# A change to a kernel

A Trainium2 kernel in raw Bass. Each change is traced through the code before it is run; then its result is given, and at the end why.

## The inputs

From the reference program:

~~~python
D_MODEL = 1024
BATCH = 1
SEQ = 256
DEPTH = 2
GRID_W = 64
CTX_LEN = 256
N_MIXERS = 4
Q_BLOCK = 128
ROPE_THETA = 10000.0
NORM_EPS = 1e-6
CONV_WIDTH = 31
CONV_PAD = CONV_WIDTH // 2
GQA_HEADS = 16
GQA_KV_HEADS = 4
GQA_GROUP = GQA_HEADS // GQA_KV_HEADS
GQA_HEAD_DIM = D_MODEL // GQA_HEADS
POOL_WINDOWS = (2, 4, 8, 16)
POOL_GROUP = D_MODEL // len(POOL_WINDOWS)
MLA_HEADS = 16
MLA_NOPE = 64
MLA_ROPE = 32
MLA_V = 64
MLA_QK = MLA_NOPE + MLA_ROPE
MLA_Q_LORA = 768
MLA_KV_LORA = 256
D_FF = 4 * D_MODEL
N_CONV = (DEPTH + 3) // N_MIXERS
N_GQA = (DEPTH + 2) // N_MIXERS
N_POOL = (DEPTH + 1) // N_MIXERS
N_MLA = DEPTH // N_MIXERS
MEM_LEN = 256
EPS = 1e-6
N_NORMS = 8
D_FF_2 = 2816
RW_HEADS = 8
RW_HEAD_DIM = 64
RW_WIDTH = RW_HEADS * RW_HEAD_DIM
RW_DECAY_RANK = 64
RW_AAA_RANK = 64
RW_GATE_RANK = 128
RW_LN_EPS = 64e-5
RW_SIZES = (RW_WIDTH, RW_WIDTH, RW_WIDTH, RW_DECAY_RANK, RW_AAA_RANK, RW_GATE_RANK)
RT_HEADS = 4
RT_KEY_DIM = 128
RT_VAL_DIM = 128
def setup_inputs(seed=0):
    out = dict(first_inputs(seed))
    for name, value in second_inputs(seed + 1).items():
        if name != "x":
            out[name + "_2"] = value
    return out
def setup_inputs(seed=0):
    import zlib
    import numpy as np
    out = dict(_drawn_inputs(seed))
    spreads = {}
    factors = {'conv_b_dw': 3.282,
     'conv_ln_b': 5.32,
     'gqa_q_norm': 8.0,
     'gqa_k_norm': 8.0,
     'rw_ln_g_2': 4.845,
     'rw_ln_b_2': 4.373,
     'rt_gn_g_2': 3.887,
     'rt_gn_b_2': 3.958,
     'dsa_q_norm_g_2': 6.167,
     'dsa_kv_norm_g_2': 8.0,
     'sc_conv_b_2': 48.675}
    for name, (base, spread) in spreads.items():
        noise = np.random.default_rng([zlib.crc32(name.encode()), seed]).standard_normal(out[name].shape)
        drawn = base * np.exp(spread * noise) if base else spread * noise
        out[name] = __import__('jax').numpy.asarray(drawn.astype(out[name].dtype))
    for name, factor in factors.items():
        out[name] = (out[name] * factor).astype(out[name].dtype)
    return out
~~~

## The kernel

This version passes the check below. Parts that the changes do not touch are left out, as marked.

~~~python
from contextlib import ExitStack, contextmanager
import numpy as np
import concourse.bass as bass
from concourse import mybir
F32 = mybir.dt.float32
F32R = mybir.dt.float32r
ACT = mybir.ActivationFunctionType
ALU = mybir.AluOpType
AX = mybir.AxisListType.X
P = 128
T = 256
D = 1024
KT = D // P
RING = 4
WHOLE = 3
HALVES = 3
# ... lines 17 to 25 left out
GROUP_PANELS = 2 * KT
# ... lines 27 to 29 left out
MOD_PAIRS = -(-(5 * GROUP_PANELS - PW1_PANELS) // 2)
GATE_TAPS, LOWER_TAPS = 10, 5
SHARED_TAPS = 12
CONV_TILES = 6
DIAGS = 8
SEG = T + 2 * PAD
RW_C = 64
RW_LEVELS = 6
TOPK = 64
NEG = -1.0e30
TAKEN = -3.0e38
EPS = 1e-6
VECTORS = (
    [("c", 16), ("b_mod", 96), ("norm1", 16), ("norm2", 16), ("dw", TAPS * KT), ("dw_b", KT), ("ln_g", KT),
# ... lines 44 to 53 stand in the diff
        at[name] = (n, width)
        n += width
    return at, n
# ... lines 57 to 64 stand in the diff
FIRST = first_stream()
NATIVE_AT = [n for n, kind in enumerate(FIRST) if kind == "m"]
SPLIT_AT = [n for n, kind in enumerate(FIRST) if kind == "s"]
MLP0 = []
for quarter in range(4):
    MLP0 += [("up", t) for t in range(8 * quarter + (quarter > 0), min(8 * quarter + 9, 32))]
    MLP0 += [("down", 8 * quarter + j) for j in range(8)]
def constant_arrays():
# ... lines 73 to 78 stand in the diff
        for i in range(P):
            first = i % (2 * half) < half
            m[i + half if first else i - half, i] = -1.0 if first else 1.0
        return m
    c["gqa_rot"], c["rt_rot"] = rotation(16), rotation(64)
    pos = np.arange(T)
    inv = (f(10000.0) ** (-np.arange(16, dtype=f) / f(16))).astype(f)
    ang = np.zeros((64, T), f)
    for i in range(64):
        where = (pos // 64 if i < 32 else pos % 64).astype(f)
        ang[i] = where * inv[i % 16]
    ang = np.concatenate([ang, ang])
    c["gqa_cos"] = np.concatenate([np.ones((P, T), f), np.cos(ang)], 1)
    c["gqa_sin"] = np.concatenate([np.zeros((P, T), f), np.sin(ang)], 1)
    inv = (f(10000.0) ** (-np.arange(64, dtype=f) / f(64))).astype(f)
    ang = (pos.astype(f)[None, :] * inv[:, None]).astype(f)
    ang = np.concatenate([ang, ang])
# ... lines 96 to 108 left out
    c["rw_level"] = np.concatenate(levels, 1)
    s = np.arange(T)
    c["causal"] = np.concatenate([np.where(s[None, :P] <= p[:, None], 0.0, NEG),
                                  np.where(s[None, :] <= P + p[:, None], 0.0, NEG)], 1)
    c["eps"] = np.tile(np.array([EPS, 64e-5, 0.0, 1.0]), (P, 1))
    return np.ascontiguousarray(np.concatenate([c[n].astype(f) for n, _ in CONSTS], 1))
def k_panels(w):
    n = w.shape[1] // P
    return w.reshape(KT, P, n, P).transpose(2, 1, 0, 3).reshape(n, P, D)
def group_panels(w):
    n = w.shape[1] // (4 * CHUNK)
    return w.reshape(KT, P, n, 2, D).transpose(2, 0, 3, 1, 4).reshape(-1, P, D)
def head_columns():
    heads = [8 * n + 4 * x + i for n in range(2) for i in range(4) for x in range(2)]
    return np.concatenate([np.arange(64 * h, 64 * h + 64) for h in heads])
def row_panels(w):
    return w.reshape(-1, P, D)
def weight_stream(a):
# ... lines 127 to 133 stand in the diff
        add(next(mod if kind == "m" else split))
    w_up, w_down = k_panels(a["w_ff1"][0]), a["w_ff2"][0].reshape(4, D, D)
    w_down = np.concatenate([k_panels(w_down[q]) for q in range(4)])
    for kind, n in MLP0:
        add((w_up if kind == "up" else w_down)[n])
    def mlp(layer):
        up, down = k_panels(a["w_ff1"][layer]), row_panels(a["w_ff2"][layer])
        add(up[0:1], np.stack([up[1:], down[:-1]], 1), down[-1:])
    qkv = a["gqa_w_qkv"][0]
    add(k_panels(qkv[:, 1024:1280]))
    add(k_panels(qkv[:, head_columns()]), qkv[:, 1280:1536].reshape(2, 4, P, 256).transpose(0, 2, 1, 3).reshape(2, P, D))
    add(k_panels(a["gqa_w_o"][0][head_columns()]))
    mlp(1)
    def ffn(layer, which):
        gate, up = (k_panels(a[n][layer, which]) for n in ("ffn_w_gate_2", "ffn_w_up_2"))
        down = row_panels(a["ffn_w_down_2"][layer, which])
        add(gate[0:1], up[0:1], np.stack([gate[1:], up[1:], down[:-1]], 1), down[-1:])
    def memory(layer):
        return np.concatenate([k_panels(a["xa_wk_2"][layer]), k_panels(a["xa_wv_2"][layer])])
# ... lines 153 to 192 left out
    return np.ascontiguousarray(np.concatenate([v[n] for n, _ in VECTORS], 1))
# ... lines 194 to 199 left out
        self.key, self.eng, self.plan, self.n = key, eng, plan, 0
    def step(self, ins, name=None):
        self.n += 1
        if name is not None:
            self.plan[self.key, name] = self.n
    def base(self, name):
        self.plan[self.key, name] = self.n
# ... lines 207 to 212 left out
def build(nc, const, vec, xs, mem, weights, out, plan):
    with ExitStack() as ctx:
        def sb(name, *shape, dt=F32):
            return ctx.enter_context(nc.sbuf_tensor(name, [P, *shape], dt))
        def sem(name):
            return ctx.enter_context(nc.semaphore(name))
# ... lines 219 to 229 left out
        MOD = sb("MOD", 96, 2)
        GS = sb("GS", 4, KT, 2)
        small = sb("small", 64)
        ROOTS = small[:, 48:52]
        with ExitStack() as convolution:
            HID = convolution.enter_context(nc.sbuf_tensor("HID", [P, 11, 2, 2 * T], F32R))
            CH = convolution.enter_context(nc.sbuf_tensor("CH", [P, 2, KT, 2 * T], F32R))
        arena = sb("arena", 22528)
        ps = ctx.enter_context(nc.psum_tensor("ps", [P, 8, 512], F32))
        full = [sem(f"panel_full{s}") for s in range(RING)]
        natives_done = sem("natives_done")
        lowers_ready = sem("lowers_ready")
        uppers_ready = sem("uppers_ready")
        splits_used = sem("splits_used")
        x_restored = sem("x_restored")
        pe_done, act_done, dve_done, pool_done = (sem(f"{k}_done") for k in ("pe", "act", "dve", "pool"))
        sems = {"pe": pe_done, "act": act_done, "dve": dve_done, "pool": pool_done, "native": natives_done,
                "split": splits_used}
        def at(key, name):
            return plan.get((key, name), 1)
# ... lines 250 to 253 left out
        def c(name):
            start, width = CON_AT[name]
            return con[:, start:start + width]
        def v(name, i=0, n=1):
            start, _ = VEC_AT[name]
            return vecs[:, start + i:start + i + n]
        def area(at, *shape):
            n = int(np.prod(shape))
            assert at + n <= 22528, (at, shape)
            ap = arena[:, at:at + n]
            if len(shape) == 2:
                ap = ap.rearrange("p (a b) -> p a b", a=shape[0])
            if len(shape) == 3:
                ap = ap.rearrange("p (a b c) -> p a b c", a=shape[0], b=shape[1])
            return ap
# ... lines 269 to 279 left out
        ident, ones, blk = c("ident"), c("ones"), c("blk")
        eps6, eps_rw = c("eps")[:, 0:1], c("eps")[:, 1:2]
        LAT = slice(T, 2 * T)
        ACC = lambda k: ps[:, 4 + k // 2, (k % 2) * T:(k % 2 + 1) * T]
        U = area(0, KT, 2, SEG)
        CV = area(4608, KT, 2 * T)
        SG = area(8704, 2, 2 * T)
        ROWS = area(9728, 2, CHUNK)
        SCP = area(19456, KT, 32)
        chunk = CH[:, :, :, :].rearrange("p a k t -> p (a k t)")
        UC = chunk[:, 0:4 * 2 * SEG].rearrange("p (j a g t) -> p j a g t", j=2, a=2, g=2)
        DIAG = chunk[:, 2560:2560 + DIAGS * 2 * P].rearrange("p (n a c) -> p n a c", n=DIAGS, a=2)
# ... lines 292 to 297 stand in the diff
        SGT, SUT = area(1024, 2, T), area(1536, 2, T)
        KQ = area(0, 8, 2 * T)
        GV = area(4096, 4, 2 * P)
        GO = area(5120, KT, T)
        SQ = area(7168, 2, 2 * T)
        ROT = area(8192, 2, 2 * T)
        KQR = area(9216, 2, 2 * T)
        QR, QS, QN = area(10240, 32), area(10272, 32), area(10304, 32)
        KQ_BANK = (0, 1, 4, 5, 0, 1)
# ... lines 307 to 339 left out
        CHUNKS = (slice(0, 64), slice(64, P))
# ... lines 341 to 366 left out
        def _(sp):
            sp.dma_start(vecs[:, :], vec).then_inc(inputs_in[1], 16)
            sp.dma_start(con[:, 0:CON_HEAD], const[:, 0:CON_HEAD]).then_inc(inputs_in[0], 16)
            total = plan.get(("panel", "total"), RING)
            for n in range(total):
                if n >= RING:
                    native, split = freed(n - RING)
                    if native:
                        sp.wait_ge(natives_done, native)
# ... lines 376 to 383 left out
        def _(pe):
# ... lines 385 to 387 left out
            def panel(i=None, back=0):
                n = NATIVE_AT[natives[0]] if natives[0] < len(NATIVE_AT) else panels[0]
                panels[0] += 1
                natives[0] += 1
                slot, value = n % RING, 16 * (n // RING + 1)
                pe.wait_ge(full[slot], value if i is None else 16 * (TURN // RING) * i + value)
                return ring[:, slot, :]
            def used(ins, name=None):
                ins.then_inc(natives_done, 1)
                if name is not None:
                    plan["native", name] = natives[0]
# ... lines 399 to 407 left out
            def column_sums(bank, src, tiles, name, what=ones, wait=None):
# ... lines 409 to 413 left out
            splits = [0]
            def split_panel(i=None):
                slot = splits[0] % HALVES
                panels[0] += 1
                splits[0] += 1
                pe.wait_ge(lowers_ready, splits[0] if i is None else splits[0] + i * TURN)
                return WS[:, slot, 0, :], WS[:, slot, 1, :]
# ... lines 421 to 424 left out
            def first_two(dsts, starts, tag, halves=lambda half, k: HS2[:, half, k, :], sums=False):
                ws = split_panel(), split_panel()
                for k in range(KT):
                    cut = slice(k * P, (k + 1) * P)
                    pe.wait_ge(act_done, at("act", f"{tag}_u{k}"))
                    for dst, w, start in zip(dsts, ws, starts):
                        pe.matmul(dst, w[0][:, cut], halves(0, k), start=(start and k == 0), stop=False, skip_group_check=True)
                        pe.matmul(dst, w[1][:, cut], halves(0, k), start=False, stop=False, skip_group_check=True)
                for k in range(KT):
                    if sums and k in (0, 5):
                        pe.wait_ge(dve_done, at("dve", f"{tag}_f{k // 5}"))
                        for j in (0, 1) if k == 0 else (4, 5):
                            ins = pe.matmul(ps[:, 2, 0:T], ones, H[:, j, LAT], start=(j == 0), stop=(j == 5), skip_group_check=True)
                        if k == 5:
                            s.step(ins.then_inc(pe_done, 1), tag + "_sum")
                    pe.wait_ge(dve_done, at("dve", f"{tag}_l{k}"))
                    for dst, w in zip(dsts, ws):
                        ins = pe.matmul(dst, w[0][:, k * P:(k + 1) * P], halves(1, k), start=False, stop=(k == KT - 1),
                                        skip_group_check=True)
                        if k == KT - 1:
                            ins.then_inc(splits_used, 1)
# ... lines 446 to 448 left out
            def split_tile(dst, name, first=True, halves=lambda half, k: HS2[:, half, k, :]):
# ... lines 450 to 453 left out
                ins.then_inc(splits_used, 1)
                plan["split", name] = splits[0]
            def hidden_loop(tag, tiles, kinds):
# ... lines 457 to 461 left out
                def up(t, i=None):
# ... lines 463 to 465 left out
                    for q in range(kinds):
# ... lines 467 to 470 left out
                        ins.then_inc(splits_used, 1)
                def down(t, i=None):
# ... lines 473 to 480 left out
                    ins.then_inc(splits_used, 1)
                n = looped(tiles, per)
                if kinds == 1:
                    first_two((ps[:, 0, 0:T], ps[:, 1, 0:T]), (True, True), tag)
                else:
                    first_two((ps[:, 0, 0:T], ps[:, 0, T:2 * T]), (True, False), tag, sums=True)
                    up(1)
                plan["split", tag + ".up1"] = splits[0]
# ... lines 489 to 493 left out
                        down(1 + b, i)
                turns(n, splits)
                for t in range(2 + n * body, tiles):
                    up(t)
                    plan["split", tag + ".last_up"] = splits[0]
                    down(t - 1)
                down(tiles - 1)
                plan["split", tag + ".last"] = splits[0]
# ... lines 502 to 508 stand in the diff
                for x in range(2):
                    rows = slice(32 * (2 * right + x), 32 * (2 * right + x) + 32)
                    ins = pe.matmul(ps[rows, MOD_BANK[g], :], SCP[:, k, :], w[:, x * CHUNK:(x + 1) * CHUNK], start=(k == 0),
                                    stop=(k == KT - 1), skip_group_check=True)
                used(ins, f"mod{g}")
            def mod_turned(g):
                pe.wait_ge(act_done, at("act", f"mod_row{g}"))
                pick = ident.rearrange("p (c x) -> p c x", c=4)[:, :, 0:2]
                for m in range(4):
                    dst = ps[:, 7, 32 * g + 8 * m:32 * g + 8 * m + 8].rearrange("p (c x) -> p c x", c=4)
                    ins = pe.matmul(dst, ROWS[:, g % 2, m * P:(m + 1) * P], pick, start=True, stop=True)
                s.step(ins.then_inc(pe_done, 1), f"mod_turned{g}")
            def folded_sums(tag, t0=0):
                for k in (0, KT - 2, KT - 1):
                    pe.wait_ge(*(after("act", f"{tag}sq{k}") if k else after("dve", f"{tag}_fold")))
                    ins = pe.matmul(ps[:, 2, 0:2 * T - t0], ones, H[:, k, t0:2 * T], start=(k == 0), stop=(k == KT - 1),
                                    skip_group_check=True)
# ... lines 526 to 540 stand in the diff
                for g, q in rest[first:last]:
                    mod_panel(g, q)
            plan["panel", "pw1"], plan["split", "pw1"] = panels[0], splits[0]
# ... lines 544 to 553 stand in the diff
                for q in range(2):
                    split_tile(ps[:, 2 * (j % 2) + q, :], f"pw1_{j}_{q}", True, conv_halves)
                    if (j, q) == (5, 1):
                        mod_turned(1)
                    n = 2 * j + q - 1
                    mod_panels(MODS_AT[n], MODS_AT[n + 1])
            taps = matrix_taps()
            def diagonal_tap(n):
# ... lines 562 to 567 left out
                x = [UC[:, j - CONV_TILES, half, :, tap:tap + T] for half in range(2)]
# ... lines 569 to 573 left out
            order = [*range(CONV_TILES - 2), CONV_TILES + 1, CONV_TILES - 2, CONV_TILES - 1, CONV_TILES]
# ... lines 575 to 618 left out
            def key_sum(u):
                pe.wait_ge(act_done, at("act", f"kq_sq{u}"))
                pe.wait_ge(act_done, at("act", "n2rms"))
                s.step(pe.matmul(ps[:, 2 + u % 2, :], blk, SQ[:, u % 2, :], start=True, stop=True).then_inc(pe_done, 1), f"kq_sum{u}")
            def query_sums(u):
                pe.wait_ge(act_done, at("act", f"kq_sq{u}"))
                pe.wait_ge(act_done, at("act", "kq_rms0"))
                pick = blk.rearrange("p (x c) -> p x c", x=2)[:, :, 0]
# ... lines 627 to 631 left out
            def kq_rotated(w):
# ... lines 633 to 635 left out
                s.step(pe.matmul(ps[:, 6 + w % 2, :], c("gqa_rot"), KQ[:, w, :], start=True, stop=True).then_inc(pe_done, 1), f"kq_rot{w}")
# ... lines 637 to 644 left out
            def value_rows(n):
# ... lines 646 to 654 left out
                ins.then_inc(splits_used, 1)
# ... lines 656 to 712 left out
            def paired_attention():
                n = len(GQA_PAIRS)
                for p in range(n + 3):
                    if p < n:
# ... lines 717 to 722 left out
                        for x in range(2):
                            rows = slice(64 * x, 64 * x + 64)
# ... lines 725 to 737 left out
                    if w >= 0:
# ... lines 739 to 742 left out
                        for l in range(4):
                            for x in range(2):
                                head = 2 * (j // 4) + x
# ... lines 746 to 776 left out
            def out_tiles(tag, wait):
                order = [*range(4, KT), *range(4)]
                for j in range(KT):
# ... lines 780 to 782 left out
                    if j >= WHOLE:
# ... lines 784 to 787 left out
                        ins.then_inc(splits_used, 1)
# ... lines 789 to 817 left out
            def split_rows(bank, n, name):
# ... lines 819 to 827 left out
                ins.then_inc(splits_used, 1)
# ... lines 829 to 889 left out
            def rotated(u):
# ... lines 891 to 894 left out
                s.step(pe.matmul(ps[:, 2 + u % 2, :], c("rt_rot"), RQK[:, u, :], start=True, stop=True).then_inc(pe_done, 1), f"rt_rot{u}")
# ... lines 896 to 952 left out
            for q in range(2):
                pe.wait_ge(dve_done, at("dve", "rw_kk2"))
                s.step(pe.matmul(ps[:, 6 + q, :], blk, EX[:, q * 512:(q + 1) * 512], start=True, stop=True).then_inc(pe_done, 1), f"rw_kksum{q}")
            pe.wait_ge(act_done, at("act", "rw_sig"))
            memory_pair("x0", 1, 2)
            for q in range(2):
                pe.wait_ge(act_done, at("act", "rw_g"))
                pe.wait_ge(dve_done, at("dve", "rw_rk"))
                s.step(pe.matmul(ps[:, 4 + q, :], blk, LW[:, q * 512:(q + 1) * 512], start=True, stop=True).then_inc(pe_done, 1), f"rw_bon{q}")
# ... lines 962 to 979 left out
            for t in range(2):
                for m in range(4):
                    for y, keys in enumerate((BF, KF)):
                        for x, ch in ((0, 0), (1, 1), (0, 1), (1, 0)):
                            rows, at_t = CHUNKS[x], t * P + 64 * ch
# ... lines 985 to 1032 left out
            def y_states(ch):
                t, a = ch // 2, 64 * (ch % 2)
                for m in range(4):
                    for x in range(2):
                        rows = slice(64 * x, 64 * x + 64)
# ... lines 1038 to 1131 left out
            s.step(pe.matmul(ps[:, 3, 0:T], ones, SQD[:, 2, :], start=True, stop=True).then_inc(pe_done, 1), "ds_kvsum")
# ... lines 1133 to 1209 left out
        def _(act):
# ... lines 1211 to 1220 left out
            def rms(tag, width, n, eps=eps6):
                act.wait_ge(pe_done, at("pe", tag + "sum"))
                s.step(act.activation(RS[:, 0, 0:width], ps[:, 2, 0:width], ACT.Sqrt, bias=eps, scale=1.0 / n).then_inc(act_done, 1),
                       tag + "rms")
            def mod_norm(tag, layer, which, segs, wait, last, shift=True, square=True, before=None):
# ... lines 1226 to 1231 left out
                for k in range(KT if shift else 0):
                    for g in segs:
                        act.wait_ge(dve_done, at("dve", f"{tag}g{k}_{g}"))
                        m = layer * 48 + 24 * which + k
                        ins = act.activation(H[:, k, g * T:(g + 1) * T], H[:, k, g * T:(g + 1) * T], ACT.Identity,
                                             bias=MOD[:, m, g:g + 1])
                        s.step(ins.then_inc(act_done, 1), f"{tag}h{k}" if g == segs[-1] else None)
            def upper(tag, n, i=None):
                split = at("split", tag) + n
                panel = SPLIT_AT[split] if split < len(SPLIT_AT) else at("panel", tag) + n
                value = 16 * (panel // RING + 1)
                act.wait_ge(full[panel % RING], value if i is None else value + i * 16 * (TURN // RING))
                if i is not None or split >= HALVES:
                    used = split - HALVES + 1
                    act.wait_ge(splits_used, used if i is None else used + i * TURN)
                act.copy(WS[:, split % HALVES, 0, :], ring[:, panel % RING, :]).then_inc(uppers_ready, 1)
# ... lines 1248 to 1253 left out
            def input_uppers(tag, src, wait, free, bias=None):
                if free:
                    act.wait_ge(splits_used, at("split", free))
# ... lines 1257 to 1263 left out
            def hidden_act(tag, tiles, kinds, func, nxt=None):
# ... lines 1265 to 1269 left out
                def step_(t, i=None):
                    if kinds == 1:
                        used = q0 + after_up(t, kinds) + 1
                        act.wait_ge(splits_used, used if i is None else used + i * TURN)
# ... lines 1274 to 1291 left out
                    for b in range(body):
                        step_(2 + b, i)
                for t in range(2 + n * body, tiles):
                    if nxt and kinds == 2 and t == tiles - 1:
                        upper(nxt, 0)
                    step_(t)
                if kinds == 2:
                    act.activation(small[:, 1:2], eps6, ACT.Sqrt)
                if nxt:
# ... lines 1301 to 1307 stand in the diff
            act.wait_ge(pool_done, at("pool", "silu_pad"))
            s.step(act.activation(SCP[:, :, 0:2], v("c", 0, 16).rearrange("p (k g) -> p k g", g=2), ACT.Silu).then_inc(act_done, 1), "silu_c")
# ... lines 1310 to 1321 stand in the diff
                                          scale=GS[:, 0, k, g:g + 1]).then_inc(act_done, 1), f"pw1_u{k}")
            upper("pw1", 2)
            act.dma_start(con[:, CON_HEAD:CON_N], const[:, CON_HEAD:CON_N]).then_inc(inputs_in[4], 16)
            for j in range(KT):
                uppers("pw1", 2 * j + 3, min(2 * j + 5, 2 * KT))
                act.wait_ge(splits_used, at("split", f"pw1_{j}_1"))
                if j >= 2:
                    act.wait_ge(dve_done, at("dve", f"glu{j - 2}"))
                s.step(act.activation(SG[:, j % 2, :], ps[:, 2 * (j % 2) + 1, :], ACT.Sigmoid).then_inc(act_done, 1), f"sig{j}")
                if j == 4:
                    mod_row(1)
            taps = matrix_taps()
            def diagonals(first, last):
                for n in range(first, last):
# ... lines 1336 to 1338 left out
                    for half in range(2):
                        w = DWS[:, half, tap * KT + j:tap * KT + j + 1].bitcast(F32)
                        s.step(act.activation(DIAG[:, n % DIAGS, half, :], ident, ACT.Identity, scale=w).then_inc(act_done, 1), f"diag{n}")
            s.step(act.copy(DWS[:, 0, :], v("dw", 0, TAPS * KT)).then_inc(act_done, 1), "dw_u")
            for j in range(CONV_TILES, KT):
                act.wait_ge(dve_done, at("dve", f"glu{j}"))
                s.step(act.copy(UC[:, j - CONV_TILES, 0, :, :], U[:, j, :, :]).then_inc(act_done, 1), f"high{j}")
# ... lines 1346 to 1353 left out
            for j in range(CONV_TILES + 1, KT):
                act.wait_ge(pe_done, at("pe", f"tap{len(taps) - 1}"))
                s.step(act.activation(CV[:, j, :], ps[:, 4 + j - CONV_TILES, :], ACT.Identity, bias=v("dw_b", j)).then_inc(act_done, 1), f"conv{j}")
# ... lines 1357 to 1359 left out
            s.step(act.activation(RS[:, 0, :], ps[:, 2, :], ACT.Sqrt, bias=eps6, scale=1.0 / D).then_inc(act_done, 1), "ln_rms")
            act.activation(small[:, 1:2], eps6, ACT.Silu)
            upper("pw2", 2)
            for k in range(KT):
                act.wait_ge(dve_done, at("dve", f"ln_n{k}"))
                s.step(act.activation(H[:, k, :], CV[:, k, :], ACT.Silu, bias=v("ln_b", k), scale=v("ln_g", k)).then_inc(act_done, 1),
                       f"ln_h{k}")
                act.wait_ge(act_done, s.n)
                s.step(act.copy(CH[:, 0, k, :], H[:, k, :]).then_inc(act_done, 1), f"pw2_u{k}")
# ... lines 1369 to 1379 left out
            for k in range(KT):
                for g in range(2):
                    part = slice(g * T, (g + 1) * T)
                    act.wait_ge(dve_done, at("dve", f"n1g{k}_{g}"))
                    s.step(act.activation(CH[:, 0, k, part], H[:, k, part], ACT.Identity, bias=mlp_shift(0, g)(k)).then_inc(act_done, 1),
# ... lines 1385 to 1388 left out
            for p, (kind, t) in enumerate(MLP0):
                if kind == "up":
                    act.wait_ge(splits_used, at("split", "mlp0") + max(p + 1, 2))
# ... lines 1392 to 1403 left out
            for k in range(KT):
                for g in range(2):
                    part = slice(g * T, (g + 1) * T)
                    act.wait_ge(dve_done, at("dve", f"n2g{k}_{g}"))
                    s.step(act.activation(CH[:, 0, k, part], H[:, k, part], ACT.Identity, bias=MOD[:, 48 + k, g:g + 1]).then_inc(act_done, 1),
                           f"gqa_u{k}")
            def kq_rms(u):
                act.wait_ge(pe_done, at("pe", f"kq_sum{u}"))
                s.step(act.activation(KQR[:, u % 2, :], ps[:, 2 + u % 2, :], ACT.Sqrt, bias=eps6, scale=1.0 / 64).then_inc(act_done, 1),
# ... lines 1413 to 1418 left out
            for u in range(UNITS):
                if u >= KEYS:
                    upper("gqa", 2 * u + 1)
                act.wait_ge(splits_used, at("split", f"kq{u}"))
# ... lines 1423 to 1439 left out
            s.step(act.activation(QR, ps[:, 2, 0:32], ACT.Sqrt, bias=eps6, scale=1.0 / 64).then_inc(act_done, 1), "q_rms")
            act.wait_ge(splits_used, at("split", "gv"))
            for q in range(2):
                s.step(act.copy(GV[:, 2 * q:2 * q + 2, :], ps[:, 4 + q, :].rearrange("p (t c) -> p t c", t=2)).then_inc(act_done, 1), "gv")
            act.wait_ge(pe_done, at("pe", "memsum"))
            s.step(act.activation(RS[:, 0, 0:T], ps[:, 3, 0:T], ACT.Sqrt, bias=eps6, scale=1.0 / D).then_inc(act_done, 1), "memrms")
# ... lines 1446 to 1457 left out
            def pt(tag, units, w):
# ... lines 1459 to 1462 left out
                s.step(act.copy(PT[:, w % 2, 0:L], ps[:, 4 + w % 2, 0:L]).then_inc(act_done, 1), f"{tag}_pt{w}")
            n_pairs = len(GQA_PAIRS)
            for p in range(n_pairs + 3):
                w = p - 2
                if 0 <= w < n_pairs:
# ... lines 1468 to 1470 left out
                    for x in range(2):
                        s.step(act.copy(PT2[:, w % 2, x, :], ps[:, 4 + x, :]).then_inc(act_done, 1), f"gqa_pt{w}")
# ... lines 1473 to 1482 left out
            for b in range(4):
                act.wait_ge(dve_done, at("dve", f"gqa_o{4 * b + 3}"))
                s.step(act.copy(HS2[:, 0, 2 * b:2 * b + 2, :], GO[:, 2 * b:2 * b + 2, :]).then_inc(act_done, 1), f"go_high{b}")
# ... lines 1486 to 1536 left out
            def memory_out(tag, i, bank):
                if i < 2:
                    evacuate(f"{tag}_kv{i}", "native", XK[:, 2 * i:2 * i + 2, :], ps[:, bank, :].rearrange("p (x t) -> p x t", x=2))
                else:
                    half = slice((2 * i - 4) * P, (2 * i - 2) * P)
# ... lines 1542 to 1560 left out
            def group_roots(tag, rr, n, eps):
                for q in range(2):
                    act.wait_ge(pe_done, at("pe", f"{tag}_var{q}"))
                    s.step(act.activation(rr[:, q, :], ps[:, 2 + q, :], ACT.Sqrt, bias=eps, scale=1.0 / n).then_inc(act_done, 1), f"{tag}_rms{q}")
# ... lines 1565 to 1571 left out
            act.wait_ge(splits_used, at("split", "rt_v"))
# ... lines 1573 to 1590 left out
            act.wait_ge(natives_done, at("native", "rw_low"))
            for m in range(4):
                s.step(act.activation(LW[:, m * T:(m + 1) * T], ps[:, m // 2, (m % 2) * T:(m % 2 + 1) * T], ACT.Sigmoid,
                                      bias=v("w0", m)).then_inc(act_done, 1))
                s.step(act.activation(AA[:, m * T:(m + 1) * T], ps[:, 2 + m // 2, (m % 2) * T:(m % 2 + 1) * T],
                                      ACT.Sigmoid, bias=v("a0", m)).then_inc(act_done, 1), "rw_sig")
            for q in range(2):
                s.step(act.copy(RWG[:, 2 * q:2 * q + 2, :], ps[:, 4 + q, :].rearrange("p (m t) -> p m t", m=2)).then_inc(act_done, 1), "rw_g")
# ... lines 1599 to 1614 left out
            def halves(product, t, name, dst):
                act.wait_ge(pe_done, at("pe", name))
                for ch in range(2):
                    s.step(act.copy(dst[CHUNKS[ch]], SOLVE(t, ch, product)).then_inc(act_done, 1), name)
# ... lines 1619 to 1628 left out
            for t in range(2):
                halves(0, t, f"rw_tv{t}", TV[:, t, :])
                act.wait_ge(pe_done, at("pe", f"rw_ta{t}"))
                for ch in range(2):
                    at_t = t * P + 64 * ch
                    s.step(act.copy(TAT[:, :, at_t:at_t + 64], ps[:, 4 * t + 2 * ch + 1, 0:T].rearrange("p (m t) -> p m t", m=4)).then_inc(act_done, 1), f"rw_ta{t}")
# ... lines 1635 to 1649 left out
            s.step(act.copy(KI, ps[:, 3, 0:T]).then_inc(act_done, 1))
# ... lines 1651 to 1658 left out
            s.step(act.activation(RS[:, 0, LAT], ps[:, 2, 0:T], ACT.Sqrt, bias=eps6, scale=1.0 / 256).then_inc(act_done, 1), "ds_cqrms")
            act.wait_ge(pe_done, at("pe", "ds_kvsum"))
            s.step(act.activation(RS[:, 1, LAT], ps[:, 3, 0:T], ACT.Sqrt, bias=eps6, scale=1.0 / 128).then_inc(act_done, 1), "ds_kvrms")
            act.activation(small[:, 1:2], eps6, ACT.Exp)
            memory_out("x1", 0, 4)
            act.wait_ge(natives_done, at("native", "ds_qi"))
            for q in range(2):
                s.step(act.copy(QI[:, 2 * q:2 * q + 2, :], ps[:, 6 + q, :].rearrange("p (m t) -> p m t", m=2)).then_inc(act_done, 1), "ds_qi")
            act.wait_ge(natives_done, at("native", "ds_q"))
            for q in range(2):
                s.step(act.copy(DQ[:, 2 * q:2 * q + 2, :], ps[:, q, :].rearrange("p (m t) -> p m t", m=2)).then_inc(act_done, 1), "ds_q")
# ... lines 1670 to 1680 left out
            act.wait_ge(natives_done, at("native", "ds_uv"))
            for q in range(2):
                s.step(act.copy(Y[:, 2 * q:2 * q + 2, :], ps[:, q, :].rearrange("p (m t) -> p m t", m=2)).then_inc(act_done, 1), f"yc{q}")
            act.wait_ge(dve_done, at("dve", "yd3"))
            s.step(act.copy(YU[:, 4:KT, :], Y[:, 4:KT, :]).then_inc(act_done, 1), "y_high1")
            act.wait_ge(act_done, at("act", "yc1"))
            s.step(act.copy(YU[:, 0:4, :], Y[:, 0:4, :]).then_inc(act_done, 1), "y_high0")
# ... lines 1688 to 1693 left out
        def _(dve):
            s = Steps("dve", dve, plan)
            mod = lambda layer, which, k, g: MOD[:, layer * 48 + which * 8 + k, g:g + 1]
            def gain_shift(n, layer, gain, which):
                sc = MOD[:, layer * 48 + which * 8:layer * 48 + which * 8 + 8, :]
                s.step(dve.scalar_tensor_tensor(out=GS[:, n, :, :], in0=sc, scalar=1.0,
                                                in1=gain.unsqueeze(2).to_broadcast([P, KT, 2]),
                                                op0=ALU.add, op1=ALU.mult).then_inc(dve_done, 1))
# ... lines 1702 to 1714 left out
            def lower(tag, n, i=None):
                split = at("split", tag) + n
                panel = SPLIT_AT[split] if split < len(SPLIT_AT) else at("panel", tag) + n
# ... lines 1718 to 1726 left out
            def input_lowers(tag, src, bias=None):
                for k in range(KT):
                    dve.wait_ge(act_done, at("act", f"{tag}_u{k}"))
                    high = HS2[:, 0, k, :].bitcast(F32)
# ... lines 1731 to 1751 left out
            def hidden_dve(tag, tiles, kinds, nxt=None, held_x=None):
# ... lines 1753 to 1757 left out
                def step_(t, i=None):
# ... lines 1759 to 1765 left out
                    if kinds == 2:
                        up = q0 + after_up(t, kinds) + 1
                        dve.wait_ge(splits_used, up if i is None else up + i * TURN)
# ... lines 1769 to 1773 left out
                        if i is not None or t >= 2:
                            used = q0 + per * (t - 1) + kinds
                            dve.wait_ge(splits_used, used if i is None else used + i * TURN)
                        dve.wait_ge(dve_done, step(2))
                    dve.wait_ge(act_done, a0 + t + 1 if i is None else a0 + t + 1 + i * body)
                    if kinds == 1 and (i is not None or t >= 2):
                        used = q0 + per * (t - 1) + kinds
                        dve.wait_ge(splits_used, used if i is None else used + i * TURN)
# ... lines 1782 to 1813 left out
            for n, which in enumerate((1, 7, 9, 15)):
                s.step(dve.tensor_scalar(HG[:, n, :], v("norm_g", which * 8, 8), 0.5, None, ALU.mult).then_inc(dve_done, 1), "half_gains")
            def mod_add(g):
                dve.wait_ge(pe_done, at("pe", f"mod_turned{g}"))
                turned = ps[:, 7, 32 * g:32 * g + 32].rearrange("p (m c x) -> p c m x", m=4, c=4)
                bias = v("b_mod", 16 * g, 16).rearrange("p (c m) -> p c m", c=4).unsqueeze(3).to_broadcast([P, 4, 4, 2])
                s.step(dve.tensor_tensor(MOD[:, 16 * g:16 * g + 16, :].rearrange("p (c m) x -> p c m x", c=4), turned, bias,
                                         ALU.add).then_inc(dve_done, 1))
            for b in range(4):
                dve.wait_ge(act_done, at("act", f"n0sq{2 * b + 1}"))
                s.step(dve.tensor_tensor(H[:, 2 * b, :], H[:, 2 * b, :], H[:, 2 * b + 1, :], ALU.add).then_inc(dve_done, 1), f"n0_add{b}")
# ... lines 1825 to 1837 stand in the diff
                                             ALU.add).then_inc(dve_done, 1))
                dve.wait_ge(act_done, at("act", f"pw1_u{k}"))
                dve.wait_ge(dve_done, s.n)
                s.step(dve.tensor_tensor(CH[:, 1, k, :], CV[:, k, :], CH[:, 0, k, :].bitcast(F32), ALU.subtract).then_inc(dve_done, 1),
                       f"pw1_l{k}")
            lower("pw1", 2)
            cv = lambda j: CV[:, j, :].rearrange("p (g t) -> p g t", g=2)
            taps = [(tap, j) for j0 in range(0, CONV_TILES, 2) for tap in range(TAPS) for j in (j0, j0 + 1)]
            taps[-2 * SHARED_TAPS:] = [(tap, j) for tap in range(SHARED_TAPS) for j in (CONV_TILES - 2, CONV_TILES - 1, CONV_TILES)]
# ... lines 1847 to 1877 left out
            for j in range(CONV_TILES, KT):
                dve.wait_ge(act_done, at("act", f"high{j}"))
# ... lines 1880 to 1886 left out
            s.step(dve.tensor_scalar(RS[:, 1, :], ps[:, 3, :], 1.0 / D, None, ALU.mult).then_inc(dve_done, 1))
# ... lines 1888 to 1910 left out
            for j in range(KT):
                if j < KT - 1:
                    next_lower(j)
                dve.wait_ge(splits_used, at("split", f"pw2_{j}"))
# ... lines 1915 to 1927 left out
            for p, (kind, t) in enumerate(MLP0):
# ... lines 1929 to 1939 left out
                else:
                    dve.wait_ge(splits_used, at("split", "mlp0") + p + 1)
# ... lines 1942 to 1966 left out
            def kq_rotated(w):
# ... lines 1968 to 1970 left out
                for half in range(2):
# ... lines 1972 to 1974 left out
                    s.step(ins.then_inc(dve_done, 1), f"kq_sin{w}" if half else None)
# ... lines 1976 to 2054 left out
            for j in range(KT):
                if j < WHOLE:
                    output_lower(j)
                dve.wait_ge(*after("native" if j < WHOLE else "split", f"wo_{j}"))
# ... lines 2059 to 2068 left out
            for k in range(KT):
                if k < 6:
                    dve.wait_ge(pe_done, at("pe", f"mlp1.acc{k // 2}"))
                else:
                    dve.wait_ge(splits_used, at("split", "mlp1.last"))
# ... lines 2074 to 2158 left out
            def xattn(tag, which, nxt, gain, held_x):
# ... lines 2160 to 2163 left out
                for q in range(2):
                    dve.wait_ge(natives_done, at("native", f"{tag}_q{2 * q + 1}"))
# ... lines 2166 to 2189 left out
            for u in range(4):
                lowers("m0", 2 * u + 3, 2 * u + 5)
                dve.wait_ge(splits_used, at("split", f"rt_qk{u}"))
# ... lines 2193 to 2197 left out
            def rotated(u):
                dve.wait_ge(pe_done, at("pe", f"rt_rot{u}"))
                if u >= 2:
                    dve.wait_ge(pool_done, at("pool", f"rt_cos{u - 2}"))
                s.step(dve.tensor_tensor(RROT[:, u % 2, :].rearrange("p (m t) -> p m t", m=2),
                                         ps[:, 2 + u % 2, :].rearrange("p (m t) -> p m t", m=2),
                                         c("rt_sin").unsqueeze(1).to_broadcast([P, 2, T]), ALU.mult).then_inc(dve_done, 1), f"rt_sin{u}")
# ... lines 2205 to 2211 left out
            for u in range(2):
                lowers("m0", 15 + 2 * u, 17 + 2 * u)
                dve.wait_ge(splits_used, at("split", f"rt_g{u}"))
# ... lines 2215 to 2218 left out
            for u in range(7):
                lowers("m0", 19 + 2 * u, min(21 + 2 * u, M0_PANELS))
                dve.wait_ge(splits_used, at("split", f"rw_p{u}"))
# ... lines 2222 to 2289 left out
            for src, dst, name in ((BF, BC, "rw_bc"), (KF, KC, "rw_kc")):
                for m in range(4):
                    s.step(dve.tensor_tensor(dst[:, m, :].rearrange("p (c t) -> p c t", c=4),
                                             src[:, m, :].rearrange("p (c t) -> p c t", c=4),
                                             PC[:, m, :].unsqueeze(2).to_broadcast([P, 4, RW_C]), ALU.mult).then_inc(dve_done, 1), name)
# ... lines 2295 to 2309 left out
            for t in range(2):
                units = slice(8 * t, 8 * t + 8)
                dve.wait_ge(dve_done, at("dve", f"rw_al{t}_0"))
                s.step(dve.tensor_tensor(TT[:, units, :], AL[:, 0, units, :], eye.unsqueeze(1).to_broadcast([P, 8, 64]), ALU.add).then_inc(dve_done, 1))
                level(1, t)
                dve.wait_ge(pe_done, at("pe", f"rw_x{t}_0"))
                for ch in range(2):
                    rows = CHUNKS[ch]
                    s.step(dve.tensor_tensor(TI[rows, units, :], SOLVE(t, ch, 0).rearrange("p (u t) -> p u t", u=8),
                                             eye[rows].unsqueeze(1).to_broadcast([64, 8, 64]), ALU.add).then_inc(dve_done, 1), f"rw_ti{t}")
            for n in range(1, RW_LEVELS):
                for t in range(2):
                    dve.wait_ge(pe_done, at("pe", f"rw_x{t}_{n}"))
                    for ch in range(2):
                        rows = CHUNKS[ch]
                        s.step(dve.tensor_tensor(H[rows, 2 * t:2 * t + 2, LAT].rearrange("p a (b t) -> p a b t", b=4),
                                                 SOLVE(t, ch, 0).rearrange("p (a b t) -> p a b t", a=2, b=4),
                                                 eye[rows].unsqueeze(1).unsqueeze(1).to_broadcast([64, 2, 4, 64]), ALU.add).then_inc(dve_done, 1),
# ... lines 2328 to 2331 left out
            for ch in range(4):
                t, lo = ch // 2, 64 * (ch % 2)
                rows = slice(lo, lo + 64)
# ... lines 2335 to 2345 left out
                if ch < 3:
                    dve.wait_ge(dve_done, s.n)
                    s.step(dve.tensor_tensor(SKP, SK[:, ch, :, :], PC[:, :, ch:ch + 1].to_broadcast([P, 4, 64]), ALU.mult).then_inc(dve_done, 1))
# ... lines 2349 to 2489 left out
    plan = {}
    for _ in range(2):
        nc = bacc.Bacc("TRN2", target_bir_lowering=False, num_devices=1)
        ins = [nc.dram_tensor(n, arrays[n].shape, F32, kind="ExternalInput").ap() for n in arrays]
# ... lines 2494 to 2503 left out
~~~

## The check

Each version is built for the chip and then run in the instruction-level simulator with its race detector on. The run must end, and the outputs must be finite and agree with the reference within bounds. A version can fail by a data race, a semaphore race, a deadlock, NaN or inf, wrong values, a read of memory that it has not written, or a refusal by the build. The simulator fills memory that was never written with NaN and refuses most reads of bytes that still belong to an earlier tile.

## Change 1, to the kernel above

~~~diff
--- before.py
+++ after.py
@@ -44,10 +44,10 @@
      ("ln_b", KT), ("gqa_q", 1), ("gqa_k", 1), ("norm_g", 128), ("mem_g", KT), ("rw_mu", 14), ("w0", 4), ("a0", 4),
      ("k_k", 4), ("k_a", 4), ("r_k", 4), ("rw_g", 4), ("rw_b", 4), ("rt_g", 4), ("rt_b", 4), ("dsa_q", 2),
      ("dsa_kv", 1), ("sc_w", 12), ("sc_b", 4)])
-CONSTS = [("ident", 128), ("ones", 128), ("eps", 4), ("blk", 128), ("gqa_rot", 128), ("rt_rot", 128), ("gqa_cos", 512),
+CONSTS = [("ident", 128), ("ones", 128), ("eps", 4), ("pick", 2), ("blk", 128), ("gqa_rot", 128), ("rt_rot", 128), ("gqa_cos", 512),
           ("gqa_sin", 512), ("rt_cos", 256), ("rt_sin", 256), ("rt_decay", 1024), ("rw_mask", 256),
           ("rw_level", 64 * RW_LEVELS), ("eye", 64), ("causal", 384)]
-CON_HEAD = 260
+CON_HEAD = 262
 def columns(table):
     at, n = {}, 0
     for name, width in table:
@@ -57,8 +57,7 @@
 VEC_AT, VEC_N = columns(VECTORS)
 CON_AT, CON_N = columns(CONSTS)
 def first_stream():
-    mods, splits = "m" * GROUP_PANELS, "s" * (2 * KT)
-    order = mods + splits[:4]
+    order = "m" * 6 + "ss" + "m" * (GROUP_PANELS - 6) + "ss"
     for n in range(2 * KT - 4):
         order += "m" * (MODS_AT[n + 1] - MODS_AT[n]) + "s"
     return order + "m" * (5 * GROUP_PANELS - MODS_AT[2 * KT - 4]) + "s" * KT
@@ -73,6 +72,7 @@
     f = np.float32
     p = np.arange(P)
     c = {"ident": np.eye(P, dtype=f), "ones": np.ones((P, P), f)}
+    c["pick"] = (p[:, None] % 32 == np.arange(2)[None, :]).astype(f)
     c["blk"] = (p[:, None] // 64 == p[None, :] // 64).astype(f)
     def rotation(half):
         m = np.zeros((P, P), f)
@@ -127,7 +127,9 @@
     out = []
     def add(*panels):
         out.extend(np.asarray(x).reshape(-1, P, D) for x in panels)
-    mod = iter(np.concatenate([group_panels(a["w_mod"][0]), group_panels(a["w_mod"][1])]))
+    head = k_panels(a["w_mod"][0][:, :2 * D])
+    head = np.stack([head[:KT], head[KT:]], 1).reshape(-1, P, D)
+    mod = iter(np.concatenate([head, group_panels(a["w_mod"][0][:, 2 * D:]), group_panels(a["w_mod"][1])]))
     pw1 = k_panels(a["conv_w_pw1"][0])
     split = iter(np.concatenate([np.stack([pw1[:KT], pw1[KT:]], 1).reshape(-1, P, D), k_panels(a["conv_w_pw2"][0])]))
     for kind in FIRST:
@@ -292,6 +294,7 @@
         DWS = chunk[:, 5120:5120 + 2 * TAPS * KT].rearrange("p (a n) -> p a n", a=2)
         RELU, RELU2 = area(19456, 2, 2 * T), area(20480, 2, 2 * T)
         MOD_BANK = (6, 5, 6, 0, 6, 0)
+        HEAD_ROW = lambda k: area(9728 + 256 * k if k < 4 else 20480 + 256 * (k - 4), 2, P)
         TILE_BANK = (0, 1, 3, 4)
         PW2 = lambda j: ps[:, TILE_BANK[j % 4], :]
         HS, HT = area(0, 2, T), area(512, 2, T)
@@ -502,7 +505,7 @@
             def mod_panel(g, q):
                 k, right = q // 2, q % 2
                 w = panel()
-                if g and q == 0 and MOD_BANK[g] in MOD_BANK[:g]:
+                if g >= 4 and q == 0:
                     pe.wait_ge(act_done, at("act", f"mod_row{g - 2}"))
                 if (g, q) == (3, 0):
                     pe.wait_ge(dve_done, at("dve", f"glu{KT - 2}"))
@@ -526,15 +529,33 @@
                 s.step(ins.then_inc(pe_done, 1), tag + "sum")
             pe.wait_ge(inputs_in[0], 16)
             pe.wait_ge(act_done, at("act", "silu_c"))
-            for q in range(6):
-                mod_panel(0, q)
+            def head_mods(k):
+                if k >= 2:
+                    pe.wait_ge(act_done, at("act", f"head_row{k - 2}"))
+                for x in range(2):
+                    w = panel()
+                    for half in range(2):
+                        for quarter in range(4):
+                            n, rows = 2 * quarter + half, slice(32 * quarter, 32 * quarter + 32)
+                            ins = pe.matmul(ps[rows, 6 - k % 2, x * P:(x + 1) * P], SCP[:, n, :], w[:, n * P:(n + 1) * P],
+                                            start=(half == 0), stop=(half == 1), skip_group_check=True)
+                    used(ins, f"head{k}")
+            def head_turned(k):
+                pe.wait_ge(act_done, at("act", f"head_row{k}"))
+                if k:
+                    pe.wait_ge(dve_done, at("dve", f"head_mod{k - 1}"))
+                for x in range(2):
+                    ins = pe.matmul(ps[:, 7, 4 * k + 2 * x:4 * k + 2 * x + 2], HEAD_ROW(k)[:, x, :], c("pick"), start=True, stop=True,
+                                    skip_group_check=True)
+                s.step(ins.then_inc(pe_done, 1), f"head_turned{k}")
+            for k in range(3):
+                head_mods(k)
             for b in range(4):
                 pe.wait_ge(dve_done, at("dve", f"n0_add{b}"))
                 ins = pe.matmul(ps[:, 2, :], ones, H[:, 2 * b, :], start=(b == 0), stop=(b == 3))
             s.step(ins.then_inc(pe_done, 1), "n0sum")
-            for q in range(6, GROUP_PANELS):
-                mod_panel(0, q)
-            mod_turned(0)
+            head_mods(3)
+            head_mods(4)
             conv_halves = lambda half, k: CH[:, half, k, :]
             rest = [(g, q) for g in range(1, MOD_GROUPS) for q in range(GROUP_PANELS)]
             def mod_panels(first, last):
@@ -544,10 +565,34 @@
             for j in range(KT):
                 if j >= 2:
                     pe.wait_ge(dve_done, at("dve", f"glu{j - 2}"))
-                else:
-                    pe.wait_ge(act_done, at("act", "n0rms"))
                 if j == 0:
-                    first_two((ps[:, 0, :], ps[:, 1, :]), (True, True), "pw1", conv_halves)
+                    ws = split_panel(), split_panel()
+                    def high(k):
+                        pe.wait_ge(act_done, at("act", f"pw1_u{k}"))
+                        for q, w in enumerate(ws):
+                            for half in range(2):
+                                pe.matmul(ps[:, q, :], w[half][:, k * P:(k + 1) * P], CH[:, 0, k, :], start=(k == 0 and half == 0),
+                                          stop=False, skip_group_check=True)
+                    def low(k):
+                        pe.wait_ge(dve_done, at("dve", f"pw1_l{k}"))
+                        for q, w in enumerate(ws):
+                            ins = pe.matmul(ps[:, q, :], w[0][:, k * P:(k + 1) * P], CH[:, 1, k, :], start=False, stop=(k == KT - 1),
+                                            skip_group_check=True)
+                            if k == KT - 1:
+                                ins.then_inc(splits_used, 1)
+                    for k in range(KT):
+                        head_turned(k)
+                        if k in (1, 3):
+                            head_mods(5 + k // 2)
+                        if k >= 1:
+                            high(k - 1)
+                        if k >= 2:
+                            low(k - 2)
+                        if k == KT - 2:
+                            head_mods(KT - 1)
+                    high(KT - 1)
+                    low(KT - 2)
+                    low(KT - 1)
                     plan["split", "pw1_0_1"] = splits[0]
                     mod_panels(0, MODS_AT[1])
                     continue
@@ -1301,7 +1346,7 @@
                     uppers(nxt, kinds - 1, 2)
             def mod_row(g):
                 act.wait_ge(natives_done, at("native", f"mod{g}"))
-                if g >= 2:
+                if g >= 3:
                     act.wait_ge(pe_done, at("pe", f"mod_turned{g - 2}"))
                 s.step(act.copy(ROWS[:, g % 2, :], ps[:, MOD_BANK[g], :]).then_inc(act_done, 1), f"mod_row{g}")
             act.wait_ge(inputs_in[1], 16)
@@ -1310,12 +1355,21 @@
             act.wait_ge(inputs_in[0], 16)
             act.wait_ge(inputs_in[2], 16)
             squares("n0", lambda k: X[:, k, :], lambda k: H[:, k, :], KT)
+            def head_row(k):
+                act.wait_ge(natives_done, at("native", f"head{k}"))
+                s.step(act.copy(HEAD_ROW(k), ps[:, 6 - k % 2, 0:2 * P].rearrange("p (x c) -> p x c", x=2)).then_inc(act_done, 1), f"head_row{k}")
+            for k in range(3):
+                head_row(k)
             rms("n0", 2 * T, D)
-            mod_row(0)
+            for k in (3, 4):
+                head_row(k)
             uppers("pw1", 0, 2)
-            act.wait_ge(dve_done, at("dve", "n0_gain"))
             for k in range(KT):
-                act.wait_ge(dve_done, at("dve", f"n0_x{k}"))
+                if k in (1, 3):
+                    head_row(5 + k // 2)
+                if k == KT - 1:
+                    head_row(k)
+                act.wait_ge(dve_done, at("dve", f"n0_gain{k}"))
                 for g in range(2):
                     part = slice(g * T, (g + 1) * T)
                     s.step(act.activation(CH[:, 0, k, part], H[:, k, part], ACT.Identity, bias=MOD[:, k, g:g + 1],
@@ -1825,13 +1879,22 @@
             invert("n0", 2 * T)
             for k in range(KT):
                 s.step(dve.tensor_tensor(H[:, k, :], X[:, k, :], RS[:, 0, :], ALU.mult).then_inc(dve_done, 1), f"n0_x{k}")
-            mod_add(0)
-            dve.wait_ge(dve_done, s.n)
-            gain_shift(0, 0, v("norm1", 0, 8), 1)
-            plan["dve", "n0_gain"] = s.n
             lowers("pw1", 0, 2)
-            dve.wait_ge(dve_done, at("dve", "n0_gain"))
+            def head_gain(k):
+                dve.wait_ge(pe_done, at("pe", f"head_turned{k}"))
+                both_of = MOD[:, 0:2 * KT, :].rearrange("p (x k) g -> p k x g", x=2)[:, k]
+                bias = v("b_mod", 0, 2 * KT).rearrange("p (x k) -> p k x", x=2)[:, k].unsqueeze(2).to_broadcast([P, 2, 2])
+                turned = ps[:, 7, 4 * k:4 * k + 4].rearrange("p (x g) -> p x g", x=2)
+                s.step(dve.tensor_tensor(both_of, turned, bias, ALU.add).then_inc(dve_done, 1), f"head_mod{k}")
+                dve.wait_ge(dve_done, s.n)
+                s.step(dve.scalar_tensor_tensor(out=GS[:, 0, k, :], in0=MOD[:, KT + k, :], scalar=1.0,
+                                                in1=v("norm1", k).to_broadcast([P, 2]), op0=ALU.add, op1=ALU.mult).then_inc(dve_done, 1),
+                       f"n0_gain{k}")
+            head_gain(0)
             for k in range(KT):
+                if k + 1 < KT:
+                    head_gain(k + 1)
+                dve.wait_ge(dve_done, at("dve", f"n0_gain{k}"))
                 for g in range(2):
                     part = slice(g * T, (g + 1) * T)
                     s.step(dve.tensor_scalar(CV[:, k, part], H[:, k, part], GS[:, 0, k, g:g + 1], mod(0, 0, k, g), ALU.mult,
~~~

### Trace

1. Hunks, in order.
   - CONSTS gains "pick" (2 columns) after "eps"; CON_HEAD goes 260 to 262.
   - `first_stream` becomes 6 m, 2 s, 10 m, 2 s, then the old tail (GROUP_PANELS is 16).
   - `constant_arrays` builds "pick".
   - `weight_stream` lays the first 2048 columns of `w_mod[0]` as 16 k-panels, paired shift/scale.
   - `HEAD_ROW(k)` is arena 9728+256k for k<4, else 20480+256(k-4).
   - `mod_panel` waits on `mod_row` only for g>=4.
   - PE: `head_mods` (banks 6 and 5) and `head_turned` (bank 7) replace group 0; `first_two` for pw1 becomes an interleaved loop.
   - ACT: `mod_row(0)` becomes eight `head_row` copies placed around `uppers("pw1", 0, 2)`.
   - DVE: `mod_add(0)` and `gain_shift` become `head_gain(k)`.

2. Constants. 128+128+4+2 = 262, so `pick` lies within the first con DMA, and PE waits `inputs_in[0]` before its head work. pick[p, g] is 1 where p%32 == g. `HEAD_ROW(k)[:, x, :].T @ pick` therefore sums the four quadrants' row g, giving [128, 2]. The shape fits `ps[:, 7, 4k+2x : 4k+2x+2]`.

3. Weight values. `k_panels` puts K-tile n at columns n*P of the panel, and `head_mods` pairs `SCP[:, n, :]` with `w[:, n*P:(n+1)*P]`, n = 2*quarter+half. Quarter 0 sums K-tiles 0 and 1, quarter 3 sums 6 and 7. The stacked order is shift k, then scale k. DVE writes MOD[k] and MOD[8+k], matching `mod(0, 0, k, g)` and `MOD[:, KT + k, :]`. The remaining 4096 columns of `w_mod[0]` give groups 1 and 2, so the numbering holds.

4. Accumulation bits. For x=0, each quarter starts at half 0 and closes at half 1 in its own quadrant. For x=1, `start` clears the bits of the same bank and quadrants, but the x=0 sums are finished, and the Trainium skill's PSUM page says that `first_mm` clears bits and not data. The values stand.

5. Stream positions under the new order. Panels 0-5 are natives 0-5; panels 6,7 are splits 0,1; panels 8-17 are natives 6-15; panels 18,19 are splits 2,3. NATIVE_AT[6..9] = 8, 9, 10, 11, and SPLIT_AT[0..1] = 6, 7. With RING = 4 the slots are:
   - head0: panels 0,1 in slots 0,1
   - head1: panels 2,3 in slots 2,3
   - head2: panels 4,5 in slots 0,1
   - splits 0,1: panels 6,7 in slots 2,3
   - head3: panels 8,9 in slots 0,1
   - head4: panels 10,11 in slots 2,3

6. Loading. The SP loop goes through n in order, and for n >= RING it takes `freed(n - RING)` and waits. Panels 4 and 5 need head0 done, 6 and 7 need head1, 8 and 9 need head2. Panels 10 and 11 reuse the slots of 6 and 7, which are split panels. Their reader on ACT is `act.copy(WS[:, split % HALVES, 0, :], ring[:, panel % RING, :]).then_inc(uppers_ready, 1)`. The split wait in the SP loop is in left-out lines; whichever counter it names, freeing slot 2 without that copy would overwrite an unread panel.

7. Can ACT reach that copy before head4 is required? ACT's printed order is `head_row(0..2)`, `rms("n0", ...)`, then `for k in (3, 4): head_row(k)`, then `uppers("pw1", 0, 2)`. `head_row(4)` begins with `act.wait_ge(natives_done, at("native", "head4"))`. `used` is called after each x, so the plan holds 2*(4+1) = 10 for head4. ACT must see natives_done = 10 before it copies panel 6.

8. Can natives_done reach 10 otherwise? Natives 8 and 9 belong to PE's `head_mods(4)`. Its `panel()` gets n = 10, slot 2, value 16*(10//4+1) = 48 on `full[2]`. Panels 2 and 6 bring `full[2]` to 32; only the load of panel 10 gives 48. That load stands behind the release of panel 6. PE does no later native before `head_mods(4)`, so natives_done stops at 8.

9. Could another engine release panel 6? DVE's `lowers("pw1", 0, 2)` forms the lower half of the split. Its body is left out, but the PE takes WS halves 0 and 1 as upper and lower parts, and the lower part is what remains once the upper is removed. Even if DVE used only the ring panel, ACT's own copy would still be a pending read of slot 2. No printed line lets panel 6 be counted as consumed without ACT's copy.

10. The earlier trips close without trouble. head3 needs panels 8 and 9, freed by head2's natives 4 and 5; its bank 5 wait is `head_row1`, done. `head_row(3)` waits natives_done 8, which is reached. `rms` needs `n0sum`, which PE issues before `head_mods(3)`, and its `n0_add` inputs follow ACT's squares, issued before `head_row(0)`. The stop is exactly at head4.

11. The cycle: SP waits for panel 6 to be consumed; the consumption waits for ACT's `upper("pw1", 0)`; ACT waits at `head_row(4)` for natives_done 10; PE waits for `full[2]` = 48; that is SP's load of panel 10. The former order put 16 m ahead of any s, so `mod_row(0)` before the uppers needed no split slot; the new order makes panels 10 and 11 depend on it.

12. Other places.
   - Bank 7: `head_turned(k)` waits `head_mod{k-1}`, so PE never writes while DVE reads the previous pair.
   - Banks 6 and 5: `head_mods(k)` waits `head_row{k-2}`. `mod_panel(1, 0)` on bank 5 follows `high(7)`, which waits `pw1_u7`, issued on ACT after `head_row(7)`.
   - The removed `n0rms` wait for j=1 is implied by `pw1_u0`, later on ACT.
   - HEAD_ROW 0-3 fill 9728-10751, exactly ROWS. `mod_row(1)` and `mod_row(2)` write there after natives that PE issues behind `head_turned(3)`, and matmuls complete in program order.

13. Weighing. Arithmetic, banks and new operands hold up. The ring cycle involves no timing: it is met on every schedule, before any output is produced. The forecast is a hang near the start, with PE at `full[2]`, ACT at `natives_done`, and SP before panel 10.

Verdict before the run: it deadlocks (chance of passing: 4 in 100).

### Result

The version deadlocked.

~~~text
DeadlockException: Deadlock detected!
simulate(): machine quiescent with 60 timeline(s) still parked — deadlock:
  core 0 I-13328: parked on SemWait { wait: SyncWait { sync_type: semaphore, id: 104, ant_name: Some("natives_done"), wait_mode: sem_ge_imm, wait_value: Some(10), wait_reg: None }, receive_overhead_ns: 8 }
  core 0 I-16045: parked on SemWait { wait: SyncWait { sync_type: semaphore, id: 106, ant_name: Some("uppers_ready"), wait_mode: sem_ge_imm, wait_value: Some(1), wait_reg: None }, receive_overhead_ns: 7 }
[cut]
~~~

## Trying a fix

Steps 7 to 11 found it: `natives_done` 10 is ACT's wait in `head_row(4)`, and `uppers_ready` 1, likely DVE's in `lowers("pw1", 0, 2)`, awaits the first upper. The uppers must precede `head_row(4)`; panels 6 and 7 need only head1.

~~~diff
--- before.py
+++ after.py
@@ -1362,7 +1362,7 @@
                 head_row(k)
             rms("n0", 2 * T, D)
+            uppers("pw1", 0, 2)
             for k in (3, 4):
                 head_row(k)
-            uppers("pw1", 0, 2)
             for k in range(KT):
                 if k in (1, 3):
~~~

ACT can copy panels 6 and 7 once head1 is done, DVE can follow after `n0rms`, and panels 10 and 11 can load. The later natives 10 to 15 use panels 12 to 17, whose slots come from natives two pairs earlier, so no second cycle shows. The risk is a race that the hang hid, chiefly over `HEAD_ROW` at 20480 or bank 7, because some users of the arena are left out. Chance of passing: 85 in 100.

The patched version passed the check.

The run confirms that the stream closes once the uppers precede `head_row(4)`, and no race appeared over `HEAD_ROW` or bank 7; the patched version was not run on a chip. The try's sentence that ACT can copy panels 6 and 7 once head1 is done holds only for their loads: in the patched order ACT's copies also stand behind `head_row(2)`, which waits for head2, and behind `rms`, which waits for `n0sum`. Neither of these needs panel 10, so the ring still closes. The patch cures the fault and keeps the whole change. The copies `head_row(3)` and `head_row(4)` now queue behind both upper copies on ACT, though the fault involved only `head_row(4)`. That the second waiter is DVE's `lowers` rests on left-out lines.

## Why change 1 failed

The rule is from the code: one queue's in-order wait must not precede the read that frees a ring slot which the awaited work needs. Before the change the stream held 16 natives ahead of any split, so `mod_row(0)` could wait for all of them before `uppers("pw1", 0, 2)` without needing a slot that a split panel held.

A chip would hang too, since the same semaphore waits could never be met (not run).

The trace in hindsight. The forecast was right, by the true cause. Steps 7 and 8 decided it: head4 plans 2*(4+1) = 10 natives, panel 10 needs `full[2]` = 48, and panels 2 and 6 bring only 32. Steps 6 and 9 rested on left-out lines for the SP's split wait and the body of `lower`; the parked wait on `uppers_ready` for 1 agrees that the first upper copy was never made. The checks of step 12 on banks and HEAD_ROW fit the patched version, which differs from the failing one only in where `uppers` stands.

To carry over. When a shared panel ring's stream is reordered, map each panel to its slot and check that every engine reads the panel it frees before it waits for work that needs the slot's next panel.
